# A change to a kernel

A Trainium2 kernel in raw Bass. Each change is traced through the code before it is run; then its result is given, and at the end why.

## The inputs

From the reference program:

~~~python
D_MODEL = 1024
BATCH = 1
SEQ = 128
DEPTH = 2
DEC_BATCH = 1
DEC_SEQ = 512
PAST_LEN = 128
GRID_W = 64
CONV_WIDTH = 256
NA_HEADS = 4
NA_HEAD_DIM = 64
NA_WIDTH = NA_HEADS * NA_HEAD_DIM
NA_KH = 8
NA_KW = 16
MLA_HEADS = 4
MLA_Q_LORA = 256
MLA_KV_LORA = 128
MLA_NOPE_DIM = 64
MLA_ROPE_DIM = 32
MLA_V_DIM = 64
MLA_WIDTH = MLA_HEADS * MLA_V_DIM
FN_GROUPS = 4
FN_GROUP_DIM = 64
FN_WIDTH = FN_GROUPS * FN_GROUP_DIM
MIX_WIDTH = CONV_WIDTH + NA_WIDTH + MLA_WIDTH + FN_WIDTH
PROJ_SIZES = (CONV_WIDTH, CONV_WIDTH, CONV_WIDTH, NA_WIDTH, NA_WIDTH, NA_WIDTH, MLA_Q_LORA, MLA_KV_LORA, MLA_ROPE_DIM, FN_WIDTH)
PROJ_WIDTH = sum(PROJ_SIZES)
N_EXPERTS = 16
N_EXPERT_GROUPS = 4
EXPERTS_PER_GROUP = N_EXPERTS // N_EXPERT_GROUPS
TOP_K = 2
EXPERT_FF = 256
ROPE_THETA = 10000.0
Q_BLOCK = 128
EPS = 1e-6
NEG_INF = -1e30
kernel_name = 'hybrid_flow_conv_na_mla_fnet_moe_step'
~~~

The reference program's inputs, by name, type and shape:

~~~text
x_prompt: float32 [1, 128, 1024]
x_sample: float32 [1, 512, 1024]
cache_na_k: float32 [1, 2, 4, 128, 64]
cache_na_v: float32 [1, 2, 4, 128, 64]
cache_mla_ckv: float32 [1, 2, 128, 128]
cache_mla_krope: float32 [1, 2, 128, 32]
c: float32 [1, 1024]
c_ctx: float32 [1024]
w_ada: float32 [2, 1024, 6144]
b_ada: float32 [2, 6144]
norm1: float32 [2, 1024]
norm2: float32 [2, 1024]
w_in: float32 [2, 1024, 2208]
conv_w: float32 [2, 3, 256]
na_rpb: float32 [2, 4, 15, 31]
mla_gq: float32 [2, 256]
mla_wq_up: float32 [2, 256, 384]
mla_gkv: float32 [2, 128]
mla_wkv_up: float32 [2, 128, 512]
w_fn: float32 [2, 256, 256]
w_out: float32 [2, 1024, 1024]
w_router: float32 [1024, 16]
b_router: float32 [16]
w1: float32 [2, 16, 1024, 256]
w3: float32 [2, 16, 1024, 256]
w2: float32 [2, 16, 256, 1024]
norm_f: float32 [1024]
~~~

## The kernel

This version passes the check below. Parts that the changes do not touch are left out, as marked.

~~~python
from contextlib import ExitStack
import numpy as np
import concourse.bass as bass
from concourse import mybir
F32 = mybir.dt.float32
I32 = mybir.dt.int32
ALU = mybir.AluOpType
ACT = mybir.ActivationFunctionType
AX = mybir.AxisListType
P = 128
DEPTH = 2
D = 1024
KD = D // P
N_LAT = 512
N_CTX = 128
N_TOK = N_LAT + N_CTX
# ... lines 17 to 19 left out
TT = N_TOK // P
# ... lines 21 to 24 left out
ROPE = 32
QK = HD + ROPE
NE = 16
FF = 256
# ... lines 29 to 35 stand in the diff
RING = 6
WIN = [0, 64, 192, 256]
BIAS_KIND = [0, 1, 1, 2]
WIN_V = [(0, 1), (6, 7), (7, 8), (2, 3)]
# ... lines 40 to 46 left out
        self.sem, self.per_layer = sem, per_layer
# ... lines 48 to 56 left out
    def add(self, key, banks=1, drains=1, at=None):
# ... lines 58 to 65 left out
        waits = {}
# ... lines 67 to 97 left out
    kind, h, t = UNITS[u]
# ... lines 99 to 116 left out
    base = plan.cursor + plan.cursor % 2
    turn = [0]
    def other(key, banks=1, drains=1):
        turn[0] += turn[0] % 2 if banks == 2 else 0
        plan.add(key, banks, drains, at=base + 4 + turn[0] % 4)
# ... lines 122 to 187 left out
HALF = N_TOK // 2
# ... lines 189 to 200 left out
NCH = len(CHUNKS)
SLOT_LOADS = [len(range(s, NCH, RING)) for s in range(RING)]
COMBINE_AT = [6, 2, 4, 6, 2]
# ... lines 204 to 210 stand in the diff
    with ctx:
        top = [0]
        def cut(n):
# ... lines 214 to 217 left out
        def view(at, *shape, parts=P, p0=0):
            n = int(np.prod(shape))
            v = arena[p0:p0 + parts, at:at + n]
            if len(shape) == 2:
                return v.rearrange("p (a b) -> p a b", a=shape[0])
            if len(shape) == 3:
                return v.rearrange("p (a b c) -> p a b c", a=shape[0], b=shape[1])
            return v
        def ints(name, *shape):
            return ctx.enter_context(nc.sbuf_tensor(name, [P, *shape], I32))
# ... lines 228 to 231 left out
        at_h = cut(KD * N_TOK)
        hT = view(at_h, KD, N_TOK)
# ... lines 234 to 236 left out
        at_y = cut(KD * N_TOK)
        xn = view(at_y, TT, D)
        yT = view(at_y, KD, N_TOK)
        xT = view(at_y, KD, N_TOK)
# ... lines 241 to 245 left out
        ident = view(cut(P), P)
        before = view(cut(P), P)
# ... lines 248 to 259 left out
        r_rel2 = view(cut(2 * TT), 2, TT)
        r_rel = r_rel2.rearrange("p a t -> p (a t)")
        r_first_row = view(cut(2 * TT), 2, TT)
        r_in = view(cut(2 * TT), 2 * TT)
        r_at_row = view(cut(2 * TT), 2 * TT)
# ... lines 265 to 276 left out
        gates = view(cut(2 * TT), 2, TT)
# ... lines 278 to 308 left out
        ys = view(at_g, 2, D)
        ff_t = view(at_g + 2 * D, 2, FF)
        at_v = cut(6 * 256)
        w_fn = view(at_v, 2, 256)
        wf = view(at_v + 512, 2, 2, 256)
        v_m = view(at_v, 6, 256)
# ... lines 315 to 319 left out
        r_log = view(at_up, N_TOK)
        ahead = [view(at_g, SLOT), view(at_ring + 5 * SLOT, SLOT), view(at_ring, SLOT),
                 view(at_a, SLOT), view(at_a + SLOT, SLOT), view(at_c, SLOT), view(at_b, SLOT), view(at_v, SLOT)]
        first = [view(at_ring + k * SLOT, SLOT) for k in range(RING)] + ahead[3:5]
        ckvT = view(at_up, 768)
        b_ada2 = view(at_d + 2 * N_TOK, 2, 512)
# ... lines 326 to 341 left out
        c_raw = view(at_g, KD, 2)
        c_exp = view(at_g + 2 * KD, KD, 2)
        zeros = view(at_g + D, D)
# ... lines 345 to 350 stand in the diff
        def rcut(*shape):
            r_at[0] += int(np.prod(shape))
            return view(r_at[0] - int(np.prod(shape)), *shape)
        r_z = rcut(TT, NE)
        r_s = rcut(TT, NE)
        r_sb = rcut(TT, NE)
        r_best = rcut(2, TT * 4)
        r_mx = rcut(TT * 4)
        r_g = rcut(TT, 4)
        r_gt = rcut(TT, 4)
        r_gm = rcut(TT)
        r_m = rcut(TT, NE)
        r_t = rcut(2, TT, NE)
        r_sel = rcut(2, TT, NE)
        r_mask = rcut(TT, NE)
        r_prev = rcut(2, NE)
        r_w = rcut(2, TT)
# ... lines 368 to 373 stand in the diff
        back_i = ints("back_i", 2 * TT)
        rounds_i = ints("rounds_i", 1)
        ps = ctx.enter_context(nc.psum_tensor("ps", [P, 8 * BANK], F32))
        tab = nc.dram_tensor("bias_tab", (HEADS, GRID_H, TAB_W, GRID_H), F32, kind="Internal").ap()
        bias_d = nc.dram_tensor("bias_rows", (P // GRID_H, HEADS, GRID_H, 3, 256), F32, kind="Internal").ap()
        mod_d = nc.dram_tensor("mod_rows", (8, 2, 512), F32, kind="Internal").ap()
        x_d = nc.dram_tensor("x_rows", (N_TOK, D), F32, kind="Internal").ap()
        h_d = nc.dram_tensor("expert_in", (NE * N_TOK, D), F32, kind="Internal").ap()
        y_d = nc.dram_tensor("expert_out", (NE * P + P, D), F32, kind="Internal").ap()
        def slots_in(e, r):
            return h_d.rearrange("(n p) d -> n p d", p=P)[bass.ds(e * ROUNDS + r, 1)].rearrange("a p d -> (a p) d")
        def slots_out(e):
            return y_d[0:NE * P, :].rearrange("(e p) d -> e p d", e=NE)[bass.ds(e, 1)].rearrange("a p d -> (a p) d")
        def sem(name):
            return ctx.enter_context(nc.semaphore(name))
# ... lines 389 to 466 left out
        spare_zeroed = sem("spare_zeroed")
        back_ready = sem("back_ready")
        routed = per_layer("routed", 1)
# ... lines 470 to 475 stand in the diff
        cond_step = sem("cond_step")
        y_final = sem("y_final")
        y_out = sem("y_out")
# ... lines 479 to 482 left out
        hsT_ready = sem("hsT_ready")
# ... lines 484 to 487 left out
        back_chain = sem("back_chain")
# ... lines 489 to 491 left out
        ys_low = sem("ys_low")
        ys_high = sem("ys_high")
        ys_out = [sem(f"ys_out{b}") for b in range(2)]
        x13_in = [sem(f"x13_in{b}") for b in range(2)]
        x2_in = [sem(f"x2_in{b}") for b in range(2)]
        dve_chain = per_layer("dve_chain", DVE_CHAIN)
        block = ctx.enter_context(nc.Block())
        def wait(eng, sem, value):
            eng.wait_ge(sem, value)
            if eng is nc.gpsimd or eng is nc.sync:
                eng.sem_inc(passed, 1)
        def acquire(pe, l, key):
# ... lines 504 to 506 left out
            return ps[:, b * BANK:(b + banks) * BANK]
        def combine_at(l, t):
            b = plan.where[l + 1, ("hT", 0)][1] if l + 1 < DEPTH else 0
            return (b + COMBINE_AT[t]) % 8 * BANK
        def place(l, key):
            _, b, banks, _ = plan.where[l, key]
            return ps[:, b * BANK:(b + banks) * BANK]
# ... lines 514 to 545 left out
        def _(sp):
# ... lines 547 to 555 left out
            turns = sp.alloc_register("turns_loaded")
            sp.reg_mov(turns, 0)
# ... lines 558 to 560 left out
            for l in range(DEPTH):
                for n, chunk in enumerate(CHUNKS):
# ... lines 563 to 566 left out
                        for t in range(2, TT):
                            tokens_in(t)
                    if chunk == ("wT", 0):
                        wait(sp, x_done, sp.snap(turns, min_val=0, max_val=10) * TT + (TT + 1))
# ... lines 571 to 576 stand in the diff
                            wait(sp, dn_full if n in (0, 5) else up_full,
                                 sp.snap(done, min_val=0, max_val=160) + CREDIT - 1 + (n >= 3))
                    else:
# ... lines 580 to 606 left out
                if l + 1 == DEPTH:
                    filled(sp, l, ("mlO", 1, 0))
                    sp.dma_start(normf_row, A["norm_f"].broadcast_to((P, D))).then_inc(normf_in, 16)
# ... lines 610 to 626 left out
                def load_up(e, b, ahead):
                    wait(sp, up_full, sp.snap(done, min_val=0, max_val=160) + ahead + 1)
                    for half in range(2):
                        load_up_half(e, b, half)
                def load_down(e, b, ahead):
                    wait(sp, dn_full, sp.snap(done, min_val=0, max_val=160) + ahead + 1)
                    sp.dma_start(ring(X2[b], 2, D), A["w2"][bass.ds(l, 1), bass.ds(e, 1), :, :]
                                 .rearrange("a b (k p) n -> p (a b k) n", p=P)).then_inc(x2_in[b], 16)
                def expert_rounds():
                    wait(sp, up_full, sp.snap(done, min_val=0, max_val=160) + 1)
# ... lines 637 to 669 left out
            for t in range(TT):
                wait(sp, y_final, sp.snap(turns, min_val=2, max_val=10) * TT + (t + 1))
                sp.dma_start(O["y"][t * P:(t + 1) * P, :], h2[:, t, :]).then_inc(y_out, 16)
            wait(sp, y_out, 16 * TT)
            wait(sp, hs_first[0], sp.snap(turns, min_val=2, max_val=10) * 16 + 16)
            wait(sp, caches_out.sem, caches_out.at(DEPTH, 0))
        @block.gpsimd
        def _(pool):
            pool.memset(w_r, 0.0).then_inc(setup_done, 1)
            pool.memset(minus_half, -0.5)
            pool.memset(zeros, 0.0).then_inc(setup_done, 1)
# ... lines 681 to 684 left out
            turns = pool.alloc_register("turns_done_pool")
            pool.reg_mov(done, 0)
            pool.reg_mov(turns, 0)
# ... lines 688 to 697 left out
            def modulation_inputs(l):
                pool.dma_start(b_ada[l], A["b_ada_q"][l:l + 1].rearrange("a j (g n) -> (a j) g n", n=512)[:, 0, :]
                               .unsqueeze(1).broadcast_to((4, 32, 512))).then_inc(ada_in.sem, 16)
# ... lines 701 to 706 left out
            for l in range(DEPTH):
                ada_bias = A["b_ada_q"][bass.ds(l, 1)].rearrange("a j (g n) -> (a j) g n", n=512)
                wait(pool, x_done, pool.snap(turns, min_val=0, max_val=10) * TT + (TT + 1))
                def row(a, lo, n, parts):
                    return a[bass.ds(l, 1), lo:lo + n].broadcast_to((parts, n))
# ... lines 712 to 715 left out
                wait(pool, hs_first[0], pool.snap(turns, min_val=0, max_val=10) * 16 + 16)
# ... lines 717 to 721 left out
                pool.dma_start(wkv_up, A["mla_wkv_up"][bass.ds(l, 1)].rearrange("a p n -> (a p) n")).then_inc(small_in.sem, 16)
                pool.dma_start(ckvT[:, 512:640], A["ckv_t"][bass.ds(l, 1)].rearrange("a p n -> (a p) n")).then_inc(small_in.sem, 16)
                if l == 0:
                    for t in range(3, TT):
                        head_inverse_root(t + 1, t)
                    pool.dma_start(w_r[:, :, 0:NE], A["w_router"].rearrange("(k p) e -> p k e", p=P)).then_inc(router_in, 16)
                    pool.dma_start(y_d[NE * P:NE * P + P, :], zeros).then_inc(spare_zeroed, 16)
                wait(pool, tab_in.sem, tab_in.at(l, 16 * GRID_H))
                for kind in range(3):
                    first = OFF0 + 15 - 8 * kind
                    src = bass.AP(tensor=tab.tensor, offset=first * GRID_H,
                                  ap=[[GRID_H * TAB_W * GRID_H, HEADS], [TAB_W * GRID_H, GRID_H], [-GRID_H, 16], [1, 256]])
                    pool.dma_start(bias_d[:, :, :, kind, :].rearrange("c h r n -> h r c n"), src)\
                        .then_inc(skewed.sem, 16)
                if l == 0:
                    pool.wait_ge(spare_zeroed, 16)
# ... lines 738 to 749 left out
                pool.dma_start(h_d.rearrange("(e r p) d -> p r e d", e=NE, r=ROUNDS)[:, 0],
                               view(at_d, D).unsqueeze(1).broadcast_to((P, NE, D))).then_inc(slots_zeroed.sem, 16)
# ... lines 752 to 763 left out
                for g in range(2):
                    pool.dma_start(b_ada2[:, g, :], ada_bias[:, 1 + g, :].unsqueeze(1).broadcast_to((4, 32, 512)))\
# ... lines 766 to 773 left out
                    pool.dma_start(dst, src).then_inc(caches_out.sem, 16)
                pool.dma_start(n2q[0:64, :], A["norm2"][bass.ds(l, 1)].rearrange("a (j n) -> (a j) n", j=2)
                               .unsqueeze(1).broadcast_to((2, 32, 512))).then_inc(n2q_in.sem, 16)
                if l == 0:
                    for e in EDGES:
                        pool.dma_start(h_d.rearrange("(e r p) d -> e r p d", e=NE, r=ROUNDS)[e, 1:],
                                       y_d[NE * P:NE * P + P, :].unsqueeze(0).broadcast_to((ROUNDS - 1, P, D)))\
                            .then_inc(later_zeroed, 16)
                def mod_row(g, half, c):
                    return mod_d.rearrange("(j c) g n -> c g j n", c=2)[c, g, 2 * half:2 * half + 2, :]\
                        .unsqueeze(0).broadcast_to((P, 2, 512))
                for u, (kind, h, t) in enumerate(UNITS[:SMALL]):
                    wait(pool, inv_ready.sem, inv_ready.at(l, u + 1))
                    pr = probs[:, u % 4, 0:WIDTH[kind]]
                    pool.tensor_scalar(pr, pr, rowinv[:, u % 4:u % 4 + 1], None, ALU.mult).then_inc(probs_ready.sem, 1)
# ... lines 789 to 818 left out
                wait(pool, later_zeroed, 16 * len(EDGES))
# ... lines 820 to 827 left out
                def rounds():
                    n_rounds = pool.value_load(rounds_i[0:1, 0:1], min_val=1, max_val=5)
                    with pool.Fori(0, n_rounds) as r:
                        base = pool.snap(done, min_val=0, max_val=160)
# ... lines 832 to 837 left out
                                .then_inc(gate2_in, 16)
                        load(2, 0)
                        with pool.Fori(0, NE // 2 - 2) as i:
# ... lines 841 to 848 stand in the diff
                                pool.indirect_dma_start(
                                    out=y_a, out_offset=None, in_=y_d,
                                    in_offset=bass.IndirectOffsetOnAxis(ap=back_i[:, a * TT + t:a * TT + t + 1], axis=0))\
                                    .then_inc(yg_in[t], 16)
                        for t in range(TT):
                            head_inverse_root(pool.snap(turns, min_val=0, max_val=10) * TT + (TT + t + 1), t)
                        pool.reg_add(done, done, NE)
                        pool.reg_add(turns, turns, 1)
                rounds()
        @block.tensor
        def _(pe):
            mm, tr = pe.matmul, pe.transpose
            for s in (hsT_full, up_full, dn_full):
                pe.sem_inc(s, CREDIT)
            pe.sem_inc(ys_low, CREDIT)
            pe.sem_inc(combine_read, CREDIT)
            pe.sem_inc(ys_high, CREDIT)
# ... lines 866 to 868 left out
            turns = pe.alloc_register("turns_done_pe")
            pe.reg_mov(done, 0)
            pe.reg_mov(turns, 0)
            def both(out, lhsT, rhs_of, k, n):
                mm(out[:, 0:N_LAT], lhsT, rhs_of[:, 0:N_LAT], start=(k == 0), stop=(k == n - 1))
                return mm(out[:, N_LAT:N_TOK], lhsT, rhs_of[:, N_LAT:N_TOK], start=(k == 0), stop=(k == n - 1))
            for l in range(DEPTH):
                def modulation(out, g, ks):
                    for k in ks:
                        w = view(chunk_wait(pe, l, ("ada", g, k)), 4, 512)
                        for j in range(4):
                            ins = mm(out[32 * j:32 * j + 32, 0:512], cond[:, k, :], w[:, j, :],
                                     start=(k == ks[0]), stop=(k == ks[-1]), skip_group_check=True)
# ... lines 882 to 900 left out
                def columns_of(t):
                    out = acquire(pe, l, ("hT", t))
                    if l and t == 1:
                        pe.wait_ge(combine_read, pe.snap(turns, min_val=1, max_val=10) * TT + CREDIT)
                    pe.wait_ge(head_rows, pe.snap(turns, min_val=0, max_val=10) * TT + (t + 1))
# ... lines 906 to 928 left out
                pe.wait_ge(head_copied, pe.snap(turns, min_val=0, max_val=10) * 2 + 2)
                pe.sem_inc(psum_full, 1)
                out = acquire(pe, l, ("pN", 0))
                if l:
                    pe.wait_ge(combine_read, pe.snap(turns, min_val=1, max_val=10) * TT)
                for c in range(4):
# ... lines 935 to 937 left out
                    for i in range(2):
                        k = 2 * c + i
                        mm(out[:, 0:416], hT[:, k, 0:P], w_n[c][:, i, 0:416], start=(k == 0), stop=(k == KD - 1),
                           skip_group_check=True)
                        ins = mm(out[:, 512:1024], hT[:, k, 0:P], w_n[c][:, i, 416:928], start=(k == 0), stop=(k == KD - 1),
                                 skip_group_check=True)
# ... lines 944 to 949 left out
                def product(key, i, lhs, rhs, first, last):
                    out = place(l, (key, i))
                    for k in range(4):
                        ins = mm(out[:, 0:HALF], lhs[:, k, :], rhs[:, k, :], start=(first and k == 0), stop=(last and k == 3),
                                 skip_group_check=True)
# ... lines 955 to 1041 left out
                def key_up(p):
# ... lines 1043 to 1046 left out
                    mm(out[:, 512:768], w, ckvT[:, 512:768], start=True, stop=True).then_inc(psum_full, 1)
# ... lines 1048 to 1135 left out
                for step in range(len(UNITS) + OUT_LEAD):
                    if step < PAIRED and step % 2 == 0:
                        scores_of_pair(step)
                    for what, u in steps_at(step):
# ... lines 1140 to 1161 left out
                        else:
# ... lines 1163 to 1176 left out
                            for i, (pt, v, c) in enumerate(steps):
                                hh = 2 * p + i % 2
                                lo = 64 * (i % 2)
                                ins = mm(out[lo:lo + 64, 0:width], by_head(v, hh), pt, start=(c == 0), stop=(c == n - 1),
                                         skip_group_check=True)
# ... lines 1182 to 1204 left out
                def mixed_output(t, ks):
                    out = place(l, ("out", t))
                    for k in ks:
                        for n in range(2):
                            ins = mm(out[:, n * 512:(n + 1) * 512], yT[:, k, t * P:(t + 1) * P],
                                     w[k // 2][:, k % 2, n * 512:(n + 1) * 512], start=(k == 0), stop=(k == KD - 1),
                                     skip_group_check=True)
# ... lines 1212 to 1231 left out
                mm(out[:, 0:2 * NE], ones, bias_sum.rearrange("p c e -> p (c e)"), start=True, stop=True).then_inc(psum_full, 1)
# ... lines 1233 to 1269 left out
                for t in range(TL - 1):
                    ins = mm(out[:, (t + 1) * NE:64], ones, masks_of[:, 0:48 - t * NE], start=False, stop=(t == TL - 2),
                             skip_group_check=True)
# ... lines 1273 to 1275 left out
                mm(acquire(pe, l, "count")[:, 0:P], ones, before, start=True, stop=True).then_inc(psum_full, 1)
                copied(pe, l, ("xT", TL))
                logits(acquire(pe, l, ("rl", 1)), 1, TL * P, N_TOK).then_inc(psum_full, 1)
# ... lines 1279 to 1303 left out
                mm(out[:, 16:32], ones, masks_of[:, 64:80], start=False, stop=True, skip_group_check=True).then_inc(psum_full, 1)
# ... lines 1305 to 1324 left out
                def tokens_of(base, e, b):
                    pe.wait_ge(hsT_ready, base * 2 + e * 2)
                    for k in range(KD):
                        ins = tr(ps[:, k * P:(k + 1) * P], hs[:, b, k * P:(k + 1) * P], ident)
                    ins.then_inc(hsT_full, 1)
                def up(base, e, b):
                    pe.wait_ge(x13_in[b], base * 16 + (e - b) * 16 + 32)
                    pe.wait_ge(hsT_ready, base * 2 + e * 2 + 2)
                    w = view(at_ring + X13[b] * SLOT, KD, 2 * FF)
                    out = ps[:, (2 + b) * BANK:(3 + b) * BANK]
                    for k in range(KD):
                        ins = mm(out, hsT[b][:, k, :], w[:, k, :], start=(k == 0), stop=(k == KD - 1))
                    ins.then_inc(up_full, 1)
                def hidden(base, e, b):
                    pe.wait_ge(hid_ready, base + e + 1)
                    for f in range(2):
                        ins = tr(ps[:, (2 + b) * BANK + f * P:(2 + b) * BANK + (f + 1) * P], hid[:, b, f * P:(f + 1) * P], ident)
                    ins.then_inc(hidT_full, 1)
                def down(base, e, b):
                    pe.wait_ge(x2_in[b], base * 8 + (e - b) * 8 + 16)
                    pe.wait_ge(hidT_ready, base + e + 1)
                    pe.wait_ge(ys_low, base + e + 1)
                    pe.wait_ge(ys_high, base + e + 1)
                    w = ring(X2[b], 2, D)
                    out = ps[:, (4 + 2 * b) * BANK:(6 + 2 * b) * BANK]
                    for n in range(2):
                        for f in range(2):
# ... lines 1352 to 1367 stand in the diff
                    pe.sem_inc(passed, 1)
                    n_rounds = pe.value_load(rounds_i[0:1, 0:1], min_val=1, max_val=5)
                    with pe.Fori(0, n_rounds):
                        base = pe.snap(done, min_val=0, max_val=160)
                        turn = pe.snap(turns, min_val=0, max_val=10)
                        pe.wait_ge(combine_read, turn * TT + CREDIT)
# ... lines 1374 to 1376 left out
                        with pe.Fori(0, NE // 2 - 1) as i:
                            for b in range(2):
                                hidden(base, 2 * i + b, b)
# ... lines 1380 to 1393 stand in the diff
                rounds()
        @block.scalar
        def _(act):
            act.dma_start(ident, A["c_ident"]).then_inc(ident_in, 16)
            constants = enumerate([(before, A["c_before"]), (ones, A["c_ones"]),
# ... lines 1399 to 1401 left out
                                   (spare_row, A["c_spare"])])
# ... lines 1403 to 1405 left out
            turns = act.alloc_register("turns_done_act")
            act.reg_mov(done, 0)
            act.reg_mov(turns, 0)
# ... lines 1409 to 1423 left out
            for l in range(DEPTH):
# ... lines 1425 to 1436 left out
                def narrow(t):
# ... lines 1438 to 1441 left out
                    act.activation(nat[:, t, :], out[:, 512:1024], ACT.Copy).then_inc(bank_of(l, ("pN", t)), 1)
# ... lines 1443 to 1446 left out
                def first_part(i):
# ... lines 1448 to 1450 left out
                    act.activation(p1, out[:, 0:HALF], ACT.Copy).then_inc(p1_copied.sem, 1)
                def fifth_part(i):
                    out = filled(act, l, ("p5", i))
                    act.activation(p5, out[:, 0:HALF], ACT.Copy).then_inc(p5_copied.sem, 1)
                def first_quarter(i, dst):
                    out = filled(act, l, ("p2", i))
                    act.activation(dst, out[:, 0:HALF], ACT.Copy).then_inc(bank_of(l, ("p1", i)), 1)
                def odd_part(o):
                    out = filled(act, l, ("fnY", o))
                    act.activation(odd_y[:, o, :], out[:, BANK:BANK + N_F], ACT.Copy).then_inc(odd_ready.sem, 1)
# ... lines 1461 to 1489 left out
                def fourier_odd(ch):
                    out = filled(act, l, ("fnA", ch, 1))
                    act.activation(dftT[:, 1, ch, :], out[:, 0:N_F], ACT.Copy).then_inc(bank_of(l, ("fnA", ch, 1)), 1)
# ... lines 1493 to 1507 left out
                for p in range(2):
                    out = filled(act, l, ("kup", p))
                    act.activation(k_m[0:64, 2 * p, :], out[0:64, 0:768], ACT.Copy)
                    act.activation(k_m[0:64, 2 * p + 1, :], out[64:128, 0:768], ACT.Copy).then_inc(bank_of(l, ("kup", p)), 1)
# ... lines 1512 to 1530 left out
                for step in range(len(UNITS) + LEAD):
# ... lines 1532 to 1545 left out
                    if step >= LEAD:
# ... lines 1547 to 1559 left out
                        act.activation(dst, src, ACT.Copy).then_inc(bank_of(l, ("T", u)), 1)
# ... lines 1561 to 1565 left out
                def mixed_columns(t):
                    out = filled(act, l, ("xT", t))
                    act.activation(xT[:, 4:8, t * P:(t + 1) * P], out[:, 512:1024].rearrange("p (k n) -> p k n", k=4),
                                   ACT.Copy).then_inc(bank_of(l, ("xT", t)), 1)
                def logits_copy(g):
                    lo, hi = GROUPS[g]
                    out = filled(act, l, ("rl", g))
                    act.activation(r_log[:, lo * P:hi * P], out[:, 0:(hi - lo) * P], ACT.Copy).then_inc(bank_of(l, ("rl", g)), 1)
# ... lines 1574 to 1589 left out
                act.activation(counted, filled(act, l, "count")[:, 0:P], ACT.Copy).then_inc(bank_of(l, "count"), 1)
                logits_copy(1)
                logits_exp(1)
                act.activation(hs[:, 0, 512:1024], filled(act, l, "tokens0")[:, 512:1024], ACT.Copy)\
                    .then_inc(bank_of(l, "tokens0"), 1)
                def tokens(base, e, b):
                    act.wait_ge(hsT_full, base + e + 1 + CREDIT)
                    act.wait_ge(up_full, base + e - 1 + CREDIT)
                    act.activation(hsT[b][:, 4:8, :], ps[:, 512:1024].rearrange("p (a b) -> p a b", a=4), ACT.Copy)\
                        .then_inc(hsT_ready, 1)
                def hidden_back(base, e, b):
                    act.wait_ge(hidT_full, base + e + 1)
                    act.wait_ge(dn_full, base + e + CREDIT)
                    act.activation(hidT, ps[:, (2 + b) * BANK:(2 + b) * BANK + FF].rearrange("p (a b) -> p a b", a=2),
                                   ACT.Copy).then_inc(hidT_ready, 1)
                def hidden(base, e, b):
                    act.wait_ge(up_full, base + e + 1 + CREDIT)
                    act.wait_ge(hid_ready, base + e)
                    act.activation(ff_t[:, b, :], ps[:, (2 + b) * BANK:(2 + b) * BANK + FF], ACT.Exp, scale=-1.0)\
# ... lines 1609 to 1617 stand in the diff
                def rounds():
                    act.wait_ge(routed.sem, routed.at(l, 1))
                    if l + 1 < DEPTH:
                        act.wait_ge(ahead_used.sem, ahead_used.at(l, KD))
                    act.sem_inc(passed, 1)
                    n_rounds = act.value_load(rounds_i[0:1, 0:1], min_val=1, max_val=5)
                    with act.Fori(0, n_rounds) as r:
                        base = act.snap(done, min_val=0, max_val=160)
                        act.wait_ge(head_squares, act.snap(turns, min_val=0, max_val=10) * TT + TT)
                        def step(e, b):
                            hidden(base, e, b)
# ... lines 1629 to 1634 stand in the diff
                        act.dma_start(hs[:, 1, :], slots_in(1, r)).then_inc(hs_first[1], 16)
                        for a in range(2):
                            for t in range(TT):
                                ins = act.activation(gate_diag[:, a * TT + t, :], ident, ACT.Copy, scale=gates[:, a, t:t + 1])
                        ins.then_inc(diag_ready, 1)
                        hidden(base, 0, 0)
                        tokens(base, 1, 1)
                        with act.Fori(0, NE // 2 - 1) as i:
                            step(2 * i + 1, 1)
                            step(2 * i + 2, 0)
                        act.dma_start(hs[:, 0, :], slots_in(0, r + 1)).then_inc(hs_first[0], 16)
# ... lines 1646 to 1652 stand in the diff
                            act.wait_ge(x_done, turn * TT + (TT + t + 2))
                            head_square(turn * TT + (TT + t), t)
                        def normalised(t):
                            act.wait_ge(head_root, turn * TT + (TT + t + 1))
                            act.activation(xn[:, t, :], x[:, t, :], ACT.Copy, scale=rstd[:, 0, t:t + 1]).then_inc(head_rows, 1)
# ... lines 1658 to 1670 left out
                        act.reg_add(turns, turns, 1)
# ... lines 1672 to 1676 left out
        def _(dve):
# ... lines 1678 to 1683 left out
            V(c_raw, c_raw, c_exp, ALU.mult).then_inc(cond_step, 1)
            dve.wait_ge(cond_step, 3)
            dve.tensor_copy(cond.rearrange("p k (c n) -> p k c n", c=2),
                            c_raw.unsqueeze(3).broadcast_to((P, KD, 2, 16))).then_inc(cond_ready, 1)
            done = dve.alloc_register("experts_done_dve")
            turns = dve.alloc_register("turns_done_dve")
# ... lines 1690 to 1694 left out
            def head_row(n, t):
                dve.wait_ge(head_root, n)
                dve.tensor_scalar(xn[:, t, :], x[:, t, :], rstd[:, 0, t:t + 1], None, ALU.mult).then_inc(head_rows, 1)
            def last_row(n, t):
                dve.wait_ge(head_root, n)
                dve.scalar_tensor_tensor(out=h2[:, t, :], in0=x[:, t, :], scalar=rstd[:, 0, t:t + 1], in1=normf_row,
                                         op0=ALU.mult, op1=ALU.mult).then_inc(y_final, 1)
# ... lines 1702 to 1708 left out
            for l in range(DEPTH):
                def link(ins):
                    links[0] += 1
                    ins.then_inc(dve_chain.sem, 1)
                    dve.wait_ge(dve_chain.sem, links[0])
# ... lines 1714 to 1751 left out
                def token_sums():
# ... lines 1753 to 1757 left out
                    dve.wait_ge(head_copied, dve.snap(turns, min_val=0, max_val=10) * 2 + 2)
# ... lines 1759 to 1761 left out
                    V(t4, h21, t2, ALU.subtract).then_inc(tokens_summed.sem, 1)
                def token_sum1():
                    filled(dve, l, ("pN", TT - 1))
                    dve.wait_ge(tokens_summed.sem, tokens_summed.at(l, 1))
                    V(h12, h12, h11, ALU.subtract).then_inc(tokens_summed.sem, 1)
# ... lines 1767 to 1769 left out
                def weight_sums(i):
# ... lines 1771 to 1774 left out
                    V(s2, w21, w11, ALU.subtract).then_inc(weights_summed.sem, 1)
                def weight_sum4(i):
                    w12 = quarters(i)[1]
                    dve.wait_ge(weights_summed.sem, weights_summed.at(l, 2 * i + 1))
                    V(s4, w12, s2, ALU.subtract).then_inc(weights_summed.sem, 1)
# ... lines 1780 to 1854 left out
                def both_halves(o):
# ... lines 1856 to 1864 left out
                    V(y_o[:, N_LAT:N_TOK], re[:, N_HALF:N_F], im[:, N_HALF:N_F], ALU.add).then_inc(bank_of(l, ("fnY", o)), 1)
                r4 = rope.rearrange("p c t (a f) -> p c t a f", a=2)
                def turned_query(t):
# ... lines 1868 to 1871 left out
                    if t < TL:
                        shape = (P, HEADS, 2, 8)
                        rotate(q.rearrange("p h (a x f) -> p h a x f", a=2, x=2), r4[:, 0, t].unsqueeze(1).broadcast_to(shape),
                               r4[:, 1, t].unsqueeze(1).broadcast_to(shape), (HEADS, 2, 8)).then_inc(q_up_ready.sem, 1)
# ... lines 1876 to 1895 left out
                for t in range(TT):
                    dve.wait_ge(root_kv.sem, root_kv.at(l, t + 1))
                    dve.scalar_tensor_tensor(out=ckv_n[:, t, :], in0=ckv_n[:, t, :], scalar=rstd[:, 2, t:t + 1], in1=gkv,
                                             op0=ALU.mult, op1=ALU.mult).then_inc(ckv_ready.sem, 1)
# ... lines 1900 to 1929 left out
                dve.tensor_copy(ckvT[:, 640:768], out[:, N_LAT:N_TOK]).then_inc(bank_of(l, "ckT"), 1)
# ... lines 1931 to 1968 left out
                for step in range(len(UNITS) + OUT_LEAD):
                    if step < len(UNITS):
# ... lines 1971 to 1984 left out
                        dve.tensor_scalar(negmax[:, col], rowmax[:, col], factor, None, ALU.mult).then_inc(max_ready.sem, 1)
# ... lines 1986 to 2006 left out
                    if step in MOD_STEPS:
# ... lines 2008 to 2014 left out
                        if i == 7:
                            copied(dve, l, ("mod2", i))
                            dve.wait_ge(n2q_in.sem, n2q_in.at(l, 16))
                            dve.scalar_tensor_tensor(out=mods2[0:64, 1, :], in0=mods2[0:64, 1, :], scalar=1.0,
                                                     in1=n2q[0:64, :], op0=ALU.add, op1=ALU.mult).then_inc(mods_scaled.sem, 1)
# ... lines 2020 to 2042 left out
                def mixed(t):
                    out = filled(dve, l, ("out", t))
                    V(h2[:, t, :], out[:, 0:D], rows[:, 0, t // TL, :], ALU.mult).then_inc(bank_of(l, ("out", t)), 1)
# ... lines 2046 to 2108 left out
                def positions(g):
# ... lines 2110 to 2117 left out
                    V(r_pos[:, :, lo:hi], r_rel2[:, :, lo:hi], r_first_row[:, :, lo:hi], ALU.add).then_inc(pos_ready.sem, 1)
                def pick_rows(g):
# ... lines 2120 to 2124 left out
                    V(pick[:, lo:hi, :], counted.unsqueeze(1).broadcast_to((P, n, P)),
                      r_low[:, lo:hi].unsqueeze(2).broadcast_to((P, n, P)), ALU.is_equal).then_inc(picked.sem, 1)
# ... lines 2127 to 2159 left out
                dve.tensor_reduce(r_n[:, 0:1], total, AX.X, ALU.max).then_inc(bank_of(l, ("rank", 1)), 1)
                copied(dve, l, ("rank", 1))
                link(V(r_t, r_sel, r_s.unsqueeze(1).broadcast_to((P, 2, TT, NE)), ALU.mult))
# ... lines 2163 to 2175 stand in the diff
                    dve.wait_ge(up_full, base + e - 1 + CREDIT)
                    dve.tensor_copy(hsT[b][:, 0:4, :], ps[:, 0:512].rearrange("p (a b) -> p a b", a=4)).then_inc(hsT_ready, 1)
                def hidden(base, e, b):
                    dve.wait_ge(e_ready, base + e + 1)
                    dve.wait_ge(up_full, base + e + 1 + CREDIT)
                    lo = (2 + b) * BANK
                    f = ff_t[:, b, :]
                    dve.tensor_scalar(f, f, 1.0, None, ALU.add).then_inc(silu_chain, 1)
                    dve.wait_ge(silu_chain, (base + e) * 3 + 1)
                    dve.reciprocal(f, f).then_inc(silu_chain, 1)
                    dve.wait_ge(silu_chain, (base + e) * 3 + 2)
                    V(f, ps[:, lo:lo + FF], f, ALU.mult).then_inc(silu_chain, 1)
                    dve.wait_ge(silu_chain, (base + e) * 3 + 3)
# ... lines 2189 to 2210 stand in the diff
                        base = dve.snap(done, min_val=0, max_val=160)
                        turn = dve.snap(turns, min_val=0, max_val=10)
                        def step(e, b):
                            tokens(base, e + 1, 1 - b)
                            hidden(base, e, b)
# ... lines 2216 to 2219 left out
                        hidden(base, 0, 0)
# ... lines 2221 to 2223 left out
                        hidden(base, NE - 1, 1)
# ... lines 2225 to 2227 left out
                        def update(t):
                            y_t = y_2nd[:, t, :]
                            lo = combine_at(l, t)
                            dve.wait_ge(combine_full, turn * TT + (t + 1))
                            V(y_t, ps[:, lo:lo + D], rows[:, 0, t // TL, :], ALU.mult).then_inc(combine_read, 1)
                            dve.wait_ge(combine_read, turn * TT + (CREDIT + t + 1))
# ... lines 2234 to 2250 left out
                        dve.reg_add(turns, turns, 1)
# ... lines 2252 to 2254 left out
            assert links[0] == DVE_CHAIN * DEPTH, links[0]
            assert copies == plan.copies, {k: (copies.get(k), n) for k, n in plan.copies.items() if copies.get(k) != n}
def grid_order():
    return np.arange(N_LAT).reshape(GRID_H, GRID_W).T.ravel()
def shape_constants():
    order = grid_order()
    c = {}
    c["c_ident"] = np.eye(P, dtype=np.float32)
    c["c_before"] = np.triu(np.ones((P, P), np.float32), 1)
    c["c_ones"] = np.ones((P, P), np.float32)
    ang = 2 * np.pi * (np.outer(np.arange(HD), np.arange(HD)) % HD) / HD
    chan = np.zeros((P, 2, P))
# ... lines 2267 to 2269 left out
    c["c_chan"] = chan.astype(np.float32)
# ... lines 2271 to 2275 left out
    c["c_dft"] = np.ascontiguousarray(lat.reshape(P, -1)).astype(np.float32)
    ctx = dft(np.arange(N_CTX), N_CTX, np.arange(N_CTX)).transpose(1, 0, 2)
    c["c_dft_ctx"] = np.ascontiguousarray(ctx.reshape(P, -1)).astype(np.float32)
    pos = np.stack([order // GRID_W, order % GRID_W], -1).astype(np.float32)
    nf = ROPE // 4
    freqs = np.float32(10000.0) ** (-np.arange(nf, dtype=np.float32) / nf)
    ang = (pos[:, :, None] * freqs).astype(np.float32)
    rope = np.stack([np.cos(ang), np.sin(ang)]).reshape(2, TL, P, 2 * nf).transpose(2, 0, 1, 3)
    c["c_rope"] = np.ascontiguousarray(rope).astype(np.float32)
    c["c_slot"] = np.tile(np.arange(NE, dtype=np.float32) * N_TOK, (P, 1))
    c["c_count"] = np.tile(np.arange(NE, 0, -1, dtype=np.float32), (P, 1))
    c["c_spare"] = (NE * P + np.arange(P, dtype=np.float32))[:, None]
    c["c_limits"] = np.tile(np.arange(1, 5, dtype=np.float32) * P, (P, 1))
    masks = np.zeros((P, 3, 256), np.float32)
    for kind, t in enumerate((0, 1, 3)):
        q = (np.arange(P) // GRID_H + 16 * t)[:, None]
        k = (np.arange(256) // GRID_H + WIN[t] // GRID_H)[None]
        start = np.clip(q - NK // 2, 0, GRID_W - NK)
# ... lines 2294 to 2346 left out
~~~

## The check

Each version is built for the chip and then run in the instruction-level simulator with its race detector on. The run must end, and the outputs must be finite and agree with the reference within bounds. A version can fail by a data race, a semaphore race, a deadlock, NaN or inf, wrong values, a read of memory that it has not written, or a refusal by the build. The simulator fills memory that was never written with NaN and refuses most reads of bytes that still belong to an earlier tile. The race detector takes semaphore waits and drains, with what follows from them, as order. Queue order serves between TensorE's matmuls and transposes, except in the row-tile case below; on another engine it does not order a compute instruction's write after an earlier compute instruction's read, whatever the distance. It also counts as data races, when nothing orders them, two engines on one PSUM bank and 32-partition quadrant, reads included; two matmuls from different row tiles of one tiling mode into one bank and quadrant; and two Pool instructions in which different Q7 cores both read or both write the same 16 partitions, the cores being counted from each operand's start partition. A wait on an engine's compute instruction covers its earlier compute instructions. Most reads of SBUF or PSUM bytes last written under another tensor's name are refused, padding included.

## Change 1, to the kernel above

~~~diff
--- before.py
+++ after.py
@@ -29,7 +29,7 @@
 EPS = 1e-6
 MASKED = -1e30
 CREDIT = 2
-DVE_CHAIN = 146
+DVE_CHAIN = 149
 ROUNDS = N_TOK // P
 BANK = 512
 SLOT = 2048
@@ -204,7 +204,7 @@
 X13 = [1, 3]
 X2 = [0, 5]
 AHEAD = KD
-EDGES = [0]
+EDGES = [0, NE - 1]
 def mixer_kernel(nc, A, O):
     plan = psum_plan()
     ctx = ExitStack()
@@ -345,6 +345,8 @@
         normf_row = view(at_a, D)
         pick = view(at_a + D, TT, P)
         counted = view(at_a + D + TT * P, P)
+        last_rows = view(at_v, TT, P)
+        last_slots = view(at_v + TT * P, TT * P)
         y_1st = [view(at_d + 2 * D + t * D, D) for t in range(TL)] + [view(at_a + SLOT, D)]
         gate_diag = view(at_a + SLOT + D, 2 * TT, P)
         r_at = [at_g + 2 * D]
@@ -368,6 +370,10 @@
         r_n = rcut(8)
         r_pos = rcut(2, TT)
         r_low = rcut(TT)
+        r_last = rcut(2, TT)
+        r_high = rcut(TT)
+        r_gate2 = rcut(2, TT)
+        r_gate = rcut(TT)
         assert r_at[0] <= at_g + HEADS * 3 * 256, r_at[0] - at_g
         assert top[0] <= ARENA, top[0]
         pos_i = ints("pos_i", 2 * TT)
@@ -470,6 +476,9 @@
         scattered = per_layer("scattered", 16 * 2 * TT)
         yg_in = [sem(f"yg_in{t}") for t in range(TT)]
         diag_ready = sem("diag_ready")
+        last_picked = sem("last_picked")
+        last_full = sem("last_full")
+        last_ready = sem("last_ready")
         combine_full = sem("combine_full")
         combine_read = sem("combine_read")
         x_done = sem("x_done")
@@ -571,6 +580,8 @@
                         if l == 0:
                             wait(sp, first_used, KD)
                     if n < RING:
+                        if l and n == 0:
+                            wait(sp, yg_in[1], sp.snap(turns, min_val=1, max_val=10) * 32)
                         if l == 0 and n < 4:
                             wait(sp, first_used, n + 1)
                         if n in (0, 1, 3, 5):
@@ -841,8 +852,8 @@
                             load(2 * i + 3, 1)
                             load(2 * i + 4, 0)
                         load(NE - 1, 1)
-                        for b in range(2):
-                            wait(pool, ys_out[b], base * 8 + NE * 8)
+                        wait(pool, ys_out[0], base * 8 + NE * 8)
+                        wait(pool, ys_out[1], base * 7 + NE * 7)
                         wait(pool, back_ready, pool.snap(turns, min_val=0, max_val=10) + 1)
                         for t in range(TT):
                             for a, y_a in enumerate((y_1st[t], y_2nd[:, t, :])):
@@ -1352,16 +1363,31 @@
                             ins = mm(out[:, n * 512:(n + 1) * 512], hidT[:, f, :], w[:, f, n * 512:(n + 1) * 512],
                                      start=(f == 0), stop=(f == 1))
                     ins.then_inc(dn_full, 1)
+                def last_columns(base, turn):
+                    pe.wait_ge(last_picked, turn + 1)
+                    pe.wait_ge(hsT_ready, base * 2 + NE * 2)
+                    for t in range(TT):
+                        ins = tr(ps[:, t * P:(t + 1) * P], last_rows[:, t, :], ident)
+                    ins.then_inc(last_full, 1)
+                def combine_last(base, turn, t):
+                    if t == 0:
+                        pe.wait_ge(last_ready, turn + 1)
+                        pe.wait_ge(ys_low, base + NE + CREDIT)
+                        pe.wait_ge(ys_high, base + NE + CREDIT)
+                    if t >= 3:
+                        pe.wait_ge(combine_read, turn * TT + (CREDIT + t - 2))
+                    lo = combine_at(l, t)
+                    for n in range(2):
+                        mm(ps[:, lo + n * BANK:lo + (n + 1) * BANK], last_slots[:, t * P:(t + 1) * P],
+                           ys[:, 1, n * BANK:(n + 1) * BANK], start=True, stop=False, skip_group_check=True)
                 def combine(base, turn, t):
                     pe.wait_ge(yg_in[t], base * 2 + 32)
                     pe.wait_ge(diag_ready, turn + 1)
-                    if t >= 3:
-                        pe.wait_ge(combine_read, turn * TT + (CREDIT + t - 2))
                     lo = combine_at(l, t)
                     for a, y_a in enumerate((y_1st[t], y_2nd[:, t, :])):
                         for n in range(2):
                             ins = mm(ps[:, lo + n * BANK:lo + (n + 1) * BANK], gate_diag[:, a * TT + t, :],
-                                     y_a[:, n * BANK:(n + 1) * BANK], start=(a == 0), stop=(a == 1), skip_group_check=True)
+                                     y_a[:, n * BANK:(n + 1) * BANK], start=False, stop=(a == 1), skip_group_check=True)
                     ins.then_inc(combine_full, 1)
                 def rounds():
                     pe.wait_ge(routed.sem, routed.at(l, 1))
@@ -1380,14 +1406,19 @@
                                 tokens(base, 2 * i + 2 + b, b)
                                 down(base, 2 * i + b, b)
                                 up(base, 2 * i + 2 + b, b)
-                        for b in range(2):
-                            hidden(base, NE - 2 + b, b)
-                            down(base, NE - 2 + b, b)
+                        hidden(base, NE - 2, 0)
+                        down(base, NE - 2, 0)
+                        hidden(base, NE - 1, 1)
+                        last_columns(base, turn)
+                        down(base, NE - 1, 1)
+                        for t in range(3):
+                            combine_last(base, turn, t)
                         for t in range(3):
                             combine(base, turn, t)
                         if l + 1 < DEPTH:
                             first_columns(l + 1, turn + 1)
                         for t in range(3, TT):
+                            combine_last(base, turn, t)
                             combine(base, turn, t)
                         pe.reg_add(done, done, NE)
                         pe.reg_add(turns, turns, 1)
@@ -1609,9 +1640,10 @@
                         .then_inc(e_ready, 1)
                 def output(base, e, b):
                     act.wait_ge(dn_full, base + e + 1 + CREDIT)
-                    act.wait_ge(ys_out[b], base * 8 + (e - b) * 8)
+                    act.wait_ge(ys_out[b], base * (8 - b) + (e - b) * (8 - b))
                     lo = (4 + 2 * b) * BANK
                     act.activation(ys[:, b, 512:1024], ps[:, lo + 512:lo + 1024], ACT.Copy).then_inc(ys_high, 1)
+                def stored(base, e, b):
                     act.wait_ge(ys_high, base + e + 1 + CREDIT)
                     act.wait_ge(ys_low, base + e + 1 + CREDIT)
                     act.dma_start(slots_out(e), ys[:, b, :]).then_inc(ys_out[b], 16)
@@ -1629,6 +1661,7 @@
                             hidden_back(base, e - 1, 1 - b)
                             tokens(base, e + 1, 1 - b)
                             output(base, e - 1, 1 - b)
+                            stored(base, e - 1, 1 - b)
                         tokens(base, 0, 0)
                         act.wait_ge(scattered.sem, scattered.at(l, 16 * 2 * TT))
                         act.wait_ge(hs_first[1], base)
@@ -1646,7 +1679,11 @@
                         hidden(base, NE - 1, 1)
                         hidden_back(base, NE - 2, 0)
                         output(base, NE - 2, 0)
+                        stored(base, NE - 2, 0)
                         hidden_back(base, NE - 1, 1)
+                        turn = act.snap(turns, min_val=0, max_val=10)
+                        act.wait_ge(last_full, turn + 1)
+                        act.activation(last_slots, ps[:, 0:TT * P], ACT.Copy).then_inc(last_ready, 1)
                         output(base, NE - 1, 1)
                         turn = act.snap(turns, min_val=0, max_val=10)
                         def updated(t):
@@ -2163,13 +2200,16 @@
                 link(dve.tensor_reduce(r_w, r_t, AX.X, ALU.add))
                 link(V(r_gm, r_w[:, 0], r_w[:, 1], ALU.add))
                 link(dve.reciprocal(r_gm, r_gm))
-                V(gates, r_w, r_gm.unsqueeze(1).broadcast_to((P, 2, TT)), ALU.mult)
+                link(V(gates, r_w, r_gm.unsqueeze(1).broadcast_to((P, 2, TT)), ALU.mult))
                 link(dve.tensor_scalar(r_n[:, 1:5], limits, r_n[:, 0:1], None, ALU.is_lt))
                 link(dve.tensor_reduce(r_n[:, 5:6], r_n[:, 1:5], AX.X, ALU.add))
                 dve.tensor_scalar(rounds_i[:, 0:1], r_n[:, 5:6], 1.0, None, ALU.add).then_inc(routed.sem, 1)
                 if l + 1 < DEPTH:
                     modulation_rows(l, l + 1)
                     modulation_columns(l, l + 1)
+                link(dve.scalar_tensor_tensor(out=r_gate2, in0=r_first_row, scalar=float((NE - 1) * N_TOK), in1=gates,
+                                              op0=ALU.is_equal, op1=ALU.mult))
+                link(V(r_gate, r_gate2[:, 0], r_gate2[:, 1], ALU.add))
                 dve.tensor_copy(hs[:, 0, 0:512], filled(dve, l, "tokens0")[:, 0:512]).then_inc(bank_of(l, "tokens0"), 1)
                 def tokens(base, e, b):
                     dve.wait_ge(hsT_full, base + e + 1 + CREDIT)
@@ -2189,22 +2229,33 @@
                     V(hid[:, b, :], ps[:, lo + FF:lo + 2 * FF], f, ALU.mult).then_inc(hid_ready, 1)
                 def output(base, e, b):
                     dve.wait_ge(dn_full, base + e + 1 + CREDIT)
-                    dve.wait_ge(ys_out[b], base * 8 + (e - b) * 8)
+                    dve.wait_ge(ys_out[b], base * (8 - b) + (e - b) * (8 - b))
                     lo = (4 + 2 * b) * BANK
                     dve.tensor_copy(ys[:, b, 0:512], ps[:, lo:lo + 512]).then_inc(ys_low, 1)
                 def rows_of_round(turn):
+                    first_row = r_first_row.rearrange("p a t -> p (a t)")
                     dve.tensor_scalar(r_in, r_rel, float(P), None, ALU.is_lt).then_inc(back_chain, 1)
-                    dve.scalar_tensor_tensor(out=r_at_row, in0=r_first_row.rearrange("p a t -> p (a t)"), scalar=float(P) / N_TOK,
+                    dve.scalar_tensor_tensor(out=r_at_row, in0=first_row, scalar=float(P) / N_TOK,
                                              in1=r_rel, op0=ALU.mult, op1=ALU.add).then_inc(back_chain, 1)
-                    dve.wait_ge(back_chain, turn * 5 + 2)
+                    V(r_last, r_first_row, r_rel2, ALU.add).then_inc(back_chain, 1)
+                    dve.wait_ge(back_chain, turn * 9 + 3)
                     dve.scalar_tensor_tensor(out=r_in, in0=r_rel, scalar=0.0, in1=r_in,
                                              op0=ALU.is_ge, op1=ALU.mult).then_inc(back_chain, 1)
-                    dve.wait_ge(back_chain, turn * 5 + 3)
+                    V(r_high, r_last[:, 0], r_last[:, 1], ALU.max).then_inc(back_chain, 1)
+                    dve.wait_ge(back_chain, turn * 9 + 5)
+                    dve.scalar_tensor_tensor(out=r_in, in0=first_row, scalar=float((NE - 1) * N_TOK), in1=r_in,
+                                             op0=ALU.is_lt, op1=ALU.mult).then_inc(back_chain, 1)
+                    dve.tensor_scalar(r_high, r_high, float((NE - 1) * N_TOK), None, ALU.subtract).then_inc(back_chain, 1)
+                    dve.wait_ge(back_chain, turn * 9 + 7)
                     dve.scalar_tensor_tensor(out=r_at_row, in0=r_at_row, scalar=spare_row, in1=r_in,
                                              op0=ALU.subtract, op1=ALU.mult).then_inc(back_chain, 1)
                     dve.tensor_scalar(r_rel, r_rel, float(P), None, ALU.subtract).then_inc(back_chain, 1)
-                    dve.wait_ge(back_chain, turn * 5 + 5)
+                    dve.wait_ge(back_chain, turn * 9 + 9)
                     dve.tensor_scalar(back_i[:, :], r_at_row, spare_row, None, ALU.add).then_inc(back_ready, 1)
+                    for t in range(TT):
+                        ins = dve.tensor_scalar(last_rows[:, t, :], counted, r_high[:, t:t + 1], r_gate[:, t:t + 1],
+                                                ALU.is_equal, ALU.mult)
+                    ins.then_inc(last_picked, 1)
                 def rounds():
                     n_rounds = dve.value_load(rounds_i[0:1, 0:1], min_val=1, max_val=5)
                     with dve.Fori(0, n_rounds):
~~~

### Trace

1. The diff, hunk by hunk.
- `DVE_CHAIN` goes from 146 to 149.
- `EDGES` gains expert 15, so `later_zeroed` counts 32.
- New views `last_rows` (at_v, 640 words) and `last_slots` (at_v+640, 640 words).
- Four new `rcut` buffers, 30 words.
- New semaphores `last_picked`, `last_full`, `last_ready`.
- SP waits on `yg_in[1]` before chunk 0 of layer 1.
- Pool waits on `ys_out[1]` for `base*7 + NE*7`.
- PE gains `last_columns` (banks 0-1) and `combine_last` (start=True); `combine` becomes start=False and its `combine_read` wait moves.
- ACT splits `output` and `stored`; expert 15 is not stored; ACT copies `ps[:, 0:640]` to `last_slots`.
- DVE gains three links, `r_gate`, a 9-step `back_chain`, and the writes of `last_rows`.

2. Links. One `link` wraps the `gates` product and two more are added, all inside the layer loop: 146+3 = 149 per layer, and the assert holds. Space: `cut(6 * 256)` = 1536 words holds 1280. The 30 `rcut` words are small growth; the earlier cuts sum to under 900 against a room of 3072-2048 = 1024.

3. `ys_out` counts. Is b=1 consistent? Stores per round: experts 1, 3, ..., 13, seven DMAs, 112 = 16*7. With `base` = 16 per round, `base*7` is 112 per round.
- `output(e=1,b=1)` waits 0 in round 0, with no earlier store.
- e=3 waits (3-1)*7 = 14. The one earlier store brings the semaphore to 16; 14 is reached before the DMA has finished.
- e=5 waits 28, where two stores give 32.
- e=15 waits 98, where seven stores give 112, six give 96.
The passing code waited (e-b)*8 = 16, 32, ..., 112: one full store per pair of experts. The store per pair still adds 16; only the per-round total fell. The per-round term `base*(8-b)` is right, the within-round term `(e-b)*(8-b)` is not.

4. What does a wait for 14 order? The Trainium skill, "DMA: Bandwidth & Descriptors", states that only the full 16 means all data landed and an intermediate value tells nothing about which bytes moved. After `dve.wait_ge(ys_out[b], ...)` at 14, DVE runs `tensor_copy(ys[:, 1, 0:512], ...)`, and ACT writes `ys[:, 1, 512:1024]`, while `act.dma_start(slots_out(1), ys[:, 1, :])` may still read them. Does another wait cover the store of expert 1? `dn_full`, `ys_low`, `ys_high` are engine increments; none follows a wait for 16 on `ys_out[1]`. `ys_out[0]` waits cover other DMAs, and that page states completion is not FIFO per issuing engine.

5. How does this surface? If the simulator posts the DMA's increment as one step of 16, a wait for 14 is met only at 16, since no second store on `ys_out[1]` can be in flight: store of e=3 is issued after ACT's own wait. Then 14, 28, 42, 56, 70, 84, 98 are first met at 16, 32, 48, 64, 80, 96, 112: 14k > 16(k-1) holds for k < 8, so for every k from 1 to 7 (k=7: 98 > 96). Each wait thus lands on the right DMA, but at a value inside its increment. If the increment is seen as sixteen steps of 1, the wait is met by a partial count, a wait that different increments can meet. The Trainium skill does not say how the simulator counts it. The check takes waits as order and the value 14 lies strictly within one increment; this is a malformed wait on the semaphore itself, first met at e=3 in layer 0, round 0.

6. Round boundary for `ys[:, 1]`. `combine_last` reads it on PE; next round's `output(1)` waits `dn_full`, incremented by a later PE matmul, which covers the earlier ones. At t == 0 PE waits `ys_low` and `ys_high` at base+16+2, the copies of expert 15. Closed both ways. Pool's wait 112 per round is a full count.

7. Banks 0-1 in `last_columns`. PE waits `hsT_ready` base*2+32, both copies of expert 15's tokens, so the readers are done. ACT alone reads `ps[:, 0:640]` after `last_full`; 640 fp32 across two banks is a legal read. With b=0, `COMBINE_AT` gives banks 6, 2, 4, 6, 2; with another even b, banks 0-1 may be hit, and `last_ready` at t == 0 orders that. Banks 2-3: hidden reads precede `hid_ready` and `hidT_ready`, waited in `hidden(15)` and `down(15)`. Next round's writes to bank 0 follow the `last_ready` wait in PE order.

8. Accumulation. Three groups open with start=True in disjoint bank pairs (6, 2, 4 offset). The Trainium skill, "PSUM — Partial Sum Buffer", says `first_mm` clears only its own bank, so `combine` with start=False adds. For t=3, 4 `combine_last` keeps the wait turn*5+2+t-2 = 3, 4, after updates 0 and 1 read those banks. `first_columns` lies after combines 0-2 as before; its body is left out.

9. `back_chain`. Increments: 3, 2, 2, 2 = 9, waits at 3, 5, 7, 9. `r_last` reads `r_rel2` before the decrement, ordered by wait 3. `r_high` is written at 5 and 7, read after 9. The next round rewrites `r_high` after its wait for turn*9+3, which covers the earlier `last_rows` instructions. Two fp32 pointer scalars are legal. `r_gate` is linked before use.

10. `last_rows` and `last_slots` across rounds and aliases. DVE rewrites `last_rows` in the next round; the place of `rows_of_round` in the loop is left out, though `combine_full` waits in `update` cover the transposes. ACT rewrites `last_slots` after the next `last_full`, later in PE order than its readers. `ahead[7]` views `at_v` with SLOT words; its loads are left out (`modulation_rows` precedes on DVE). All views are of one `arena` tensor.

11. Values. `r_high` = max position − 15*640; a token of expert 15 gives its slot minus 128 per round, other tokens give negatives and a zero gate. `last_slots[slot, token]` holds the gate, so lhsT.T @ ys[:,1] gives the gated row. Masked tokens gather zeroed spare rows. All 128 slots of expert 15 enter the product, so unfilled slots must be finite: round 0 through `slots_zeroed`, later rounds through the new `EDGES` entry. `counted` as slot index rests on ones @ before, column n summing to n.

12. SP's new wait: turns*32 matches two gathers per round on `yg_in[1]`; it is reachable.

13. Weighing. The rest closes on printed lines or on lines left out. The one fault is certain in the counts: waits 14, 28, ..., 98 on `ys_out[1]` fall inside a DMA's increment of 16. It is met at expert 3 in round 0. It should be reported as a semaphore wait at a value that partial increments meet; a data race on `ys[:, 1]` is the second reading, and a pass follows only if the increment is treated as one step. The forecast is a semaphore race.

Verdict before the run: it fails with a semaphore race (chance of passing: 27 in 100).

### Result

The version failed with a semaphore race.

~~~text
SemaphoreRace: Activation (I-5813) waits for semaphore $247 ys_out1 >= 14, which can be met part-way through Activation (I-5820) (incremented it to 16): on hardware the wait may pass before all of it has landed.
~~~

## Trying a fix

Step 3 found this fault: 14 in the message is `(e - b) * (8 - b)` at e=3, b=1, base=0, inside the 16 that I-5820 adds to `ys_out1`. ACT and DVE share the slip; each needs 16 per earlier store, with only the round total at `base * 7`.

~~~diff
--- before.py
+++ after.py
@@ -1641,5 +1641,5 @@
                 def output(base, e, b):
                     act.wait_ge(dn_full, base + e + 1 + CREDIT)
-                    act.wait_ge(ys_out[b], base * (8 - b) + (e - b) * (8 - b))
+                    act.wait_ge(ys_out[b], base * (8 - b) + (e - b) * 8)
                     lo = (4 + 2 * b) * BANK
                     act.activation(ys[:, b, 512:1024], ps[:, lo + 512:lo + 1024], ACT.Copy).then_inc(ys_high, 1)
@@ -2230,5 +2230,5 @@
                 def output(base, e, b):
                     dve.wait_ge(dn_full, base + e + 1 + CREDIT)
-                    dve.wait_ge(ys_out[b], base * (8 - b) + (e - b) * (8 - b))
+                    dve.wait_ge(ys_out[b], base * (8 - b) + (e - b) * 8)
                     lo = (4 + 2 * b) * BANK
                     dve.tensor_copy(ys[:, b, 0:512], ps[:, lo:lo + 512]).then_inc(ys_low, 1)
~~~

For b=1 the waits become 0, 16, ..., 112 in a round, plus 112 for each finished round, so every one is the full count of the seven stores. For b=0 nothing changes. No space or chain count moves. The remaining risk is a second fault that the first one hid: `counted` now stays live into the rounds, and `ahead[3]` views the same words at `at_a`; the loads into it are left out. A pass is somewhat likelier than not. Chance of passing: 64 in 100.

The patched version passed the check.

The run confirms that whole-store waits on ACT and DVE close the semaphore race, and the check found no second fault behind it; the patched version was not run on a chip. The patch cures the fault and gives up neither an overlap nor a part of the change. In the forecast, "every one is the full count of the seven stores" is false: within a round only e=15's 112 is; e=3 waits for one store. The worry about loads into `ahead[3]` guessed at left-out lines. Pool's wait needed no mending.

## Why change 1 failed

The rule is the message's own: a wait must not be satisfiable part-way through one DMA's increment. The Trainium skill, "DMA: Bandwidth & Descriptors", gives the reason: the DMA engines finish independently, each with its own step.

Before the change, both terms of the wait used 8, so it always counted whole stores.

A chip is exposed too (not run): at the count of 14, up to two of the sixteen engines may still be reading `ys[:, 1, :]` when expert 3's copies overwrite it, which would corrupt expert 1's rows in `y_d`.

The trace in hindsight. Steps 3 to 5 decided it. The result settles the doubt of steps 5 and 13: the increment is not taken as one step, and the report is on the semaphore, not on `ys[:, 1]`. Step 8 (`first_columns`), step 10 (place of `rows_of_round`, loads of `ahead[7]`) and step 11 (the source of `slots_zeroed`) rested on left-out lines. The patched version alters only the two waits and passes, so the check finds no fault at those places. The trace named no second fault, and none appeared.

To carry over. When a change removes the last DMA of each round from a semaphore whose DMAs each add 16, the per-round term of each wait falls by 16 and the within-round terms stay, except in a wait that counted the removed DMA, as Pool's `NE*8`, now `NE*7`. If an earlier DMA of the round is removed, the within-round terms after it change too. Each wait on such a semaphore, where only these DMAs raise it and each is issued behind a wait for the one before it, should equal 16 times the number of DMAs that it needs.
